# A change to a kernel

A Trainium2 kernel in raw Bass. Each change is traced through the code before it is run; then its result is given, and at the end why.

## The inputs

From the reference program:

~~~python
D_MODEL = 1024
BATCH = 1
SEQ = 256
DEPTH = 1
HEAD_DIM = 64
N_HEADS_TOTAL = D_MODEL // HEAD_DIM
N_HEADS_MOBA = N_HEADS_TOTAL // 2
N_HEADS_SWA = N_HEADS_TOTAL - N_HEADS_MOBA
N_KV_SWA = 2
GQA_GROUP = N_HEADS_SWA // N_KV_SWA
MIX_WIDTH = N_HEADS_TOTAL * HEAD_DIM
MOBA_BLOCK = 256
MOBA_TOPK = 3
MOBA_QCHUNK = 16
SWA_WINDOW = 128
N_BUCKETS = 32
MAX_DISTANCE = 128
D_FF = 4 * D_MODEL
EPS = 1e-6
W_A = N_HEADS_MOBA * HEAD_DIM
W_QB = N_HEADS_SWA * HEAD_DIM
W_KVB = N_KV_SWA * HEAD_DIM
D_IN = 3 * W_A + W_QB + 2 * W_KVB
MIX_WIDTH_2 = 256
CONV_K = 3
GMLP_GROUPS = 4
GMLP_CHUNK = 128
SB_HEADS = MIX_WIDTH_2 // HEAD_DIM
FOX_HEADS = MIX_WIDTH_2 // HEAD_DIM
Q_BLOCK = 128
N_BRANCH = 4
FFN_HIDDEN = -(-8 * D_MODEL // (3 * 256)) * 256
IN_SPLIT_SIZES = (MIX_WIDTH_2, MIX_WIDTH_2, MIX_WIDTH_2, 2 * MIX_WIDTH_2, MIX_WIDTH_2, MIX_WIDTH_2, MIX_WIDTH_2,
                  MIX_WIDTH_2, MIX_WIDTH_2, MIX_WIDTH_2, FOX_HEADS, N_BRANCH * D_MODEL)
def setup_inputs(seed=0):
    out = dict(first_inputs(seed))
    for name, value in second_inputs(seed + 1).items():
        if name != "x":
            out[name + "_2"] = value
    return out
def setup_inputs(seed=0):
    import zlib
    import numpy as np
    out = dict(_drawn_inputs(seed))
    spreads = {}
    factors = {'sinks': 6.327,
     'b1': 5.465,
     'b2': 8.0,
     'gmlp_ln_g_2': 6.344,
     'gmlp_ln_b_2': 26.21,
     'fox_q_norm_g_2': 8.0,
     'fox_k_norm_g_2': 8.0,
     'b_spatial_2': 3.483,
     'norm_ffn_g_2': 3.115}
    for name, (base, spread) in spreads.items():
        noise = np.random.default_rng([zlib.crc32(name.encode()), seed]).standard_normal(out[name].shape)
        drawn = base * np.exp(spread * noise) if base else spread * noise
        out[name] = __import__('jax').numpy.asarray(drawn.astype(out[name].dtype))
    for name, factor in factors.items():
        out[name] = (out[name] * factor).astype(out[name].dtype)
    return out
~~~

## The kernel

This version passes the check below. Parts that the changes do not touch are left out, as marked.

~~~python
import numpy as np
import concourse.bass as bass
from concourse import mybir
from contextlib import ExitStack
P = 128
ROWS = 256
RT = ROWS // P
D = 1024
KT = D // P
HD = 64
SCALE = HD ** -0.5
EPS = 1e-6
NEG = -1e30
BIG = 3e38
N_HEADS = 16
N_MOBA = 8
# ... lines 17 to 23 left out
D_FF = 4 * D
MIX = 256
FF2 = 2816
N_BRANCH = 4
UNIT = 1024
RING = 4
FIRST_RING = 6
AHEAD = 3
# ... lines 32 to 38 left out
C_GATE = C_F + 4
# ... lines 40 to 47 left out
U_PROJ2 = U_DOWN1 + D_FF // P
U_GB = U_PROJ2 + 22
U_OUT2 = U_GB + N_BRANCH * (KT + 2)
U_UP2 = U_OUT2 + KT
U_DOWN2 = U_UP2 + 2 * FF2 // P
U_END = U_DOWN2 + FF2 // P
ADA_FIRST = 2 * KT
# ... lines 55 to 57 left out
def ada_units_after(u):
    first = ADA_FIRST + sum(ada_after(v) for v in range(u))
# ... lines 60 to 69 left out
BIAS_AFTER = [5, 19]
# ... lines 71 to 83 left out
ROWS_OUT1, ROWS_DOWN1, ROWS_GATE0, ROWS_OUT2, ROWS_DOWN2 = 0, 1, 2, 10, 11
# ... lines 85 to 87 left out
N_IN1, N_Y1, N_FF1, N_Y2, N_MIX, N_FF2 = range(6)
RSTD_ORDER = [(N_IN1, 0), (N_IN1, 1), (N_Y1, 0), (N_FF1, 0), (N_Y1, 1), (N_FF1, 1),
              (N_Y2, 0), (N_MIX, 0), (N_Y2, 1), (N_MIX, 1), (N_FF2, 0), (N_FF2, 1)]
SQUARE_ORDER = [(n, r) for n in (N_IN1, N_FF1, N_MIX, N_FF2) for r in range(RT)]
X_PROJ1, X_UP1, X_PROJ2, X_OUT2, X_UP2 = range(5)
# ... lines 93 to 110 left out
def build_program(nc, a):
# ... lines 112 to 129 left out
    out_dram = a["out"][0].rearrange("(r p) n -> p r n", p=P)
    bias_dram = nc.dram_tensor("bias_by_distance", [N_HEADS, COPIES, DIST], f32, kind="Internal").ap()
    ctx = ExitStack()
    with ctx:
        def sb(name, shape, dt=f32, scope=ctx):
            return scope.enter_context(nc.sbuf_tensor(name, shape, dt))
        def sem(name):
            return ctx.enter_context(nc.semaphore(name))
        raw_align = sb("raw_align", [P, 480])
        raw = sb("raw", [P, RING, UNIT])
        wh = sb("wh", [P, RING, UNIT], f32r)
        wl = sb("wl", [P, RING, UNIT], f32r)
        xT = sb("xT", [P, KT, 2 * ROWS], f32r)
        x_eps = sb("x_rows", [P, RT, D + 16])[:, :, 0:D + 1]
        x = x_eps[:, :, 0:D]
        xr = sb("rows_tmp", [P, RT, D])
# ... lines 146 to 156 left out
        G1 = sb("G1", [P, D])
        G2 = sb("G2", [P, D])
        b2row = sb("b2row", [1, D])
        ident = sb("ident", [P, P])
        ones = sb("ones", [P, P])
# ... lines 162 to 165 left out
        mhalf = sb("mhalf", [P, 16])
# ... lines 167 to 180 left out
        ss = sb("ss", [P, 6, RT, 2])
        ms = sb("ms", [P, 6, RT])
        rstd = sb("rstd", [P, 6, RT])
# ... lines 184 to 202 left out
        with ExitStack() as s1:
            hid = sb("hid", [P, D_FF // P, 2 * ROWS], f32r, s1)
# ... lines 205 to 228 left out
        acc = [ctx.enter_context(nc.psum_tensor(f"acc{i}", [P, 512], f32)) for i in range(4)]
        aux = [ctx.enter_context(nc.psum_tensor(f"aux{i}", [P, 512], f32)) for i in range(4)]
        first_full = [sem(f"first_full{i}") for i in range(FIRST_RING)]
        raw_full = [sem(f"raw_full{i}") for i in range(RING)]
        rounded, split_ready, unit_done, rows_ready = sem("rounded"), sem("split_ready"), sem("unit_done"), sem("rows_ready")
# ... lines 234 to 246 left out
        ss_ready, rstd_ready, normed, resid = sem("ss_ready"), sem("rstd_ready"), sem("normed"), sem("resid")
# ... lines 248 to 263 left out
        ln_stat, ln_rstd_ready, vn_ready, gmix_done, yb_ready, yb_psum = (sem(n) for n in ("ln_stat", "ln_rstd_ready", "vn_ready", "gmix_done", "yb_ready", "yb_psum"))
        y_ready = sem("y_ready")
        xc_ready, conv_ready = sem("xc_ready"), sem("conv_ready")
        fx_stat, fx_rstd_ready, fx_normed, fx_psum, fxT_ready = (sem(n) for n in ("fx_stat", "fx_rstd_ready", "fx_normed", "fx_psum", "fxT_ready"))
        z_psum, z_abs, z_exp, z_ln, sp_made, sp_masked = (sem(n) for n in ("z_psum", "z_abs", "z_exp", "z_ln", "sp_made", "sp_masked"))
# ... lines 269 to 274 stand in the diff
        def raw_slot(r):
            return raw[:, r, :] if r < RING else raw_more[:, r - RING, :]
        def col_src(w, col):
            return w[:, :, col:col + P]
        def proj1_col(k):
# ... lines 280 to 290 left out
        def _(sp):
# ... lines 292 to 297 left out
            def slot_free(place):
                if place >= FIRST_RING:
                    kind, i = STREAM[place - FIRST_RING]
                    sp.wait_ge(ada_used if kind == "ada" else split_ready, i + 1)
            def free(u):
                sp.wait_ge(split_ready, u - RING + 1)
            for place, (kind, k) in enumerate(STREAM):
                slot_free(place)
                slot, done = raw_slot(place % FIRST_RING), first_full[place % FIRST_RING]
# ... lines 307 to 321 left out
                if kind == "w" and k in BIAS_AFTER:
                    sp.wait_ge(dist_stored, 16)
                    half = BIAS_AFTER.index(k)
# ... lines 325 to 357 left out
            for k, (form, col, g) in enumerate(PROJ2):
                free(U_PROJ2 + k)
                if form == "narrow":
                    sp.dma_start(slot2(U_PROJ2 + k), w_in2[:, 2 * g:2 * g + 2, col:col + 512]).then_inc(full(U_PROJ2 + k), 16)
                else:
                    sp.dma_start(slot8(U_PROJ2 + k), col_src(w_in2, col)).then_inc(full(U_PROJ2 + k), 16)
            for n in range(N_BRANCH):
                u0 = U_GB + n * (KT + 2)
                for k in range(KT + 2):
                    free(u0 + k)
                    if k < KT:
                        src = w_in2_rows[P * k:P * (k + 1), C_GATE + D * n:C_GATE + D * (n + 1)]
                    else:
                        src = w_branch[n, P * (k - KT):P * (k - KT + 1), :]
                    sp.dma_start(raw[:, slot_of(u0 + k), :], src).then_inc(full(u0 + k), 16)
                if n == 0:
                    sp.wait_ge(normed, 3 * RT)
                    sp.dma_start(G1[:, :], a["norm_ffn_g_2"][0].partition_broadcast(P)).then_inc(gain_loaded, 16)
            for k in range(KT):
                free(U_OUT2 + k)
                sp.dma_start(raw[:, slot_of(U_OUT2 + k), :], w_out2[P * k:P * (k + 1), :]).then_inc(full(U_OUT2 + k), 16)
            with sp.Fori(0, FF2 // P // 2) as i:
                for k in range(RING):
                    free(U_UP2 + RING * i + k)
                    sp.dma_start(slot8(U_UP2 + k), w_up2[:, :, bass.ds(2 * P * i + FF2 * (k % 2) + P * (k // 2), P)])\
                        .then_inc(full(U_UP2 + k), 16)
# ... lines 384 to 394 stand in the diff
            def link(ins):
                steps[0] += 1
                ins.then_inc(pool_step, 1)
                pool.wait_ge(pool_step, steps[0])
            def rsqrt(out, tmp, in_, scale, n, done):
                link(nc.gpsimd.tensor_scalar(tmp, in_, scale, EPS, ALU.mult, ALU.add))
                nc.gpsimd.tensor_tensor(out, tmp, mhalf[:, 0:n], ALU.pow).then_inc(done, 1)
            nc.gpsimd.memset(ada_sum[:, D * C_SC1:D * (C_SC1 + 1)], 0.0).then_inc(ada_zeroed, 1)
            link(nc.gpsimd.memset(ident[:, :], 0.0))
            nc.gpsimd.affine_select(out=ident[:, :], in_=ident[:, :], compare_op=ALU.not_equal, fill=1.0, base=0,
                                    pattern=[[-1, P]], channel_multiplier=1).then_inc(consts_made, 1)
            nc.gpsimd.memset(x_eps[:, :, D:D + 1], (EPS * D) ** 0.5)
# ... lines 407 to 428 left out
            def norm_rstd(n, r):
                mean = ss[:, n, r, 0:1]
                if n in (N_Y1, N_Y2):
                    mean = ms[:, n, r:r + 1]
                    squared = 4 * (N_Y1, N_Y2).index(n) + 2 * r
                    pool.wait_ge(bank_squared, squared + 1)
                    link(nc.gpsimd.tensor_scalar(mean, ss[:, n, r, 0:1], 1.0, EPS, ALU.mult, ALU.add))
                    pool.wait_ge(bank_squared, squared + 2)
                    link(nc.gpsimd.tensor_tensor(mean, mean, ss[:, n, r, 1:2], ALU.add))
                else:
                    pool.wait_ge(ss_ready, SQUARE_ORDER.index((n, r)) + 1)
                nc.gpsimd.tensor_tensor(rstd[:, n, r:r + 1], mean, mhalf[:, 0:1], ALU.pow).then_inc(rstd_ready, 1)
# ... lines 441 to 447 left out
            nc.gpsimd.tensor_tensor(G2[:, :], G2[:, :], xr[:, 1, :], ALU.mult).then_inc(gain_scaled, 1)
# ... lines 449 to 466 left out
            for p in range(2):
                for b in range(2):
                    pool.wait_ge(sp_made, 2 * p + b + 1)
                    diag = probs[:, b, 0:384].rearrange("p (b q) -> p b q", b=3)[:, 0:3:2, :]
                    nc.gpsimd.affine_select(out=diag, in_=diag, compare_op=ALU.is_gt, fill=0.0, base=0,
                                            pattern=[[0, 2], [1, P]], channel_multiplier=-1).then_inc(sp_masked, 1)
                for b in range(2):
                    pool.wait_ge(w_exped, 2 * p + b + 1)
# ... lines 475 to 482 stand in the diff
            def round_unit(full, raw_unit, wait_full, wait_free, s):
                act.wait_ge(full, wait_full)
                if wait_free is not None:
                    act.wait_ge(unit_done, wait_free)
                A(wh[:, s, :], raw_unit, ACT.Copy).then_inc(rounded, 1)
            def round_static(u):
                if u < U_END:
                    r, count = raw_place(u)
                    full = (first_full if u < U_UP1 else raw_full)[r]
                    round_unit(full, raw_slot(r), 16 * count, u - RING + 1 if u >= RING else None, slot_of(u))
            def round_looped(u0, i, k):
                s, count = raw_place(u0 + k)
                round_unit(raw_full[s], raw_slot(s), 16 * count + 16 * i, u0 + k - RING + 1 + RING * i, s)
            junk = [t[:, 0:D + 1] for t in (act_all, val_all)]
            def square_rows(n, r):
                A(junk[r if n == N_IN1 else 1], x_eps[:, r, :], ACT.Square, scale=D ** -0.5, accum_out=ss[:, n, r, 0:1]).then_inc(ss_ready, 1)
            def square_banks(n, r, rows, u_last):
                for c in range(2):
                    g = 2 * r + c
                    if g < 3:
                        act.wait_ge(rows_ready, 3 * rows + g + 1)
                    else:
                        act.wait_ge(unit_done, u_last + 1)
                    A(junk[0][:, 512 * c:512 * (c + 1)], acc[g][:, :], ACT.Square, scale=D ** -0.5, accum_out=ss[:, n, r, c:c + 1])\
                        .then_inc(bank_squared, 1)
            def from_transposed(t, r, kts, scale, bias=None):
                for kt in kts:
# ... lines 510 to 515 left out
                    src = aux[2 * r + kt // 4][:, P * (kt % 4):P * (kt % 4 + 1)]
# ... lines 517 to 529 left out
            def from_transposed_both(t, scale, bias, units):
                for kt in range(KT):
# ... lines 532 to 535 left out
                    A(tmpT[:, kt % 4, :], aux[kt // 2][:, ROWS * (kt % 2):ROWS * (kt % 2) + ROWS], ACT.Identity,
                      scale=scale[:, kt:kt + 1], bias=bias[:, kt:kt + 1]).then_inc(tmpT_done, 2)
# ... lines 538 to 574 left out
            for kt in range(KT):
                act.wait_ge(mod_psum, kt // 4 + 1)
                A(junk[0][:, P * kt:P * (kt + 1)], acc[kt // 4][:, P * (kt % 4):P * (kt % 4 + 1)], ACT.Identity,
                  accum_out=modT[:, M_SH1 + kt:M_SH1 + kt + 1]).then_inc(shift_summed, 1)
# ... lines 579 to 601 left out
            def exp_head(h):
                for r in range(RT):
                    act.wait_ge(scored, 2 * h + r + 1)
                    lo, n = (0, 128) if r == 0 else (129, 256)
# ... lines 606 to 610 left out
                    A(probs[:, b, lo:lo + n], logits[:, b, lo:lo + n], ACT.Exp, bias=nmax[:, h, r:r + 1], scale=-1.0,
                      accum_out=lsum[:, h, r:r + 1]).then_inc(exped, 1)
# ... lines 613 to 617 left out
            def copy_probsT(h):
# ... lines 619 to 622 left out
                src = aux[2] if h < N_HEADS else aux[1 + b]
# ... lines 624 to 661 left out
            with act.Fori(0, D_FF // P // RING) as i:
                for k in range(RING):
                    round_looped(U_UP1 + AHEAD, i, k)
                    act.wait_ge(unit_done, U_UP1 + k + 1 + RING * i)
                    act.wait_ge(hid_ready, RING * i + k + 1)
                    A(act_t[:, k, :], acc[k][:, 0:ROWS], ACT.Relu, bias=vT[:, bass.ds(V_B1 + k + RING * i, 1)]).then_inc(acc_free, 1)
                    act.wait_ge(acc_free, F_PROJ1 + k + 1 + RING * i)
                    A(hid[:, RING * i + k, 0:ROWS], act_t[:, k, :], ACT.Square).then_inc(hid_hi, 1)
                    if k == 1:
                        act.wait_ge(g2_used, i + 1)
                        act.dma_start(xr[:, 0, :], w_ada_rows[bass.ds(P * i, P), D * C_G2:]).then_inc(g2_full, 16)
            with act.Fori(0, D_FF // P // RING - 1) as i:
                for k in range(RING):
                    round_looped(U_DOWN1 + AHEAD, i, k)
            round_static(U_PROJ2 - 1)
            gain_rows(1)
            act.wait_ge(ws_psum, 1)
            A(wspT[:, :, :], aux[2][:, :].rearrange("p (g t) -> p g t", g=4), ACT.Copy).then_inc(ws_copied, 1)
            act.wait_ge(late_loaded, 16 * 6)
            A(wfh[:, :, :], wf[:, :, :], ACT.Copy).then_inc(wf_split, 1)
            square_banks(N_Y2, 0, ROWS_DOWN1, U_PROJ2 - 1)
            round_static(U_PROJ2)
            act.wait_ge(resid, 3)
            square_rows(N_MIX, 0)
            round_static(U_PROJ2 + 1)
# ... lines 687 to 695 stand in the diff
                    round_static(U_PROJ2 + k + AHEAD)
                act.wait_ge(unit_done, U_PROJ2 + k + 1)
                if k == 3:
                    for r in range(RT):
                        A(gu[:, r, :], acc[r][:, :], ACT.Gelu_apprx_tanh).then_inc(acc_free, 1)
                elif 4 <= k < 6:
                    A(sbT[:, k - 4, :], acc[k - 2][:, 0:ROWS], ACT.Copy, scale=SCALE).then_inc(acc_free, 1)
                elif 6 <= k < 8:
                    A(sbT[:, k - 4, :], acc[k - 6][:, 0:ROWS], ACT.Copy).then_inc(acc_free, 1)
                elif k == 11:
                    for r in range(RT):
                        A(svq[:, r, :], acc[2 + r][:, :], ACT.Copy).then_inc(acc_free, 1)
                elif k == 15:
                    for r in range(RT):
                        A(fkv[:, r, :], acc[r][:, :], ACT.Copy).then_inc(acc_free, 1)
                elif 16 <= k < 20:
                    A(cbc[:, k - 16, :], acc[(2, 3, 0, 1)[k - 16]][:, 0:ROWS], ACT.Copy).then_inc(acc_free, 1)
            def softplus_exps(p):
# ... lines 714 to 718 left out
                for b in range(2):
                    act.wait_ge(z_abs, 2 * p + b + 1)
                    A(logits[:, b, 0:384], logits[:, b, 0:384], ACT.Exp, scale=-1.0).then_inc(z_exp, 1)
# ... lines 722 to 725 left out
            for n in range(N_BRANCH):
                for k in range(KT + 2):
# ... lines 728 to 742 left out
                    for step, p in steps_at(ACT_STEPS, i):
# ... lines 744 to 764 left out
                        elif step == "FTQ" or step == "FTK":
# ... lines 766 to 768 left out
                            A(fT[:, 2 * s:2 * s + 2, :], aux[3 - s][:, :].rearrange("p (t n) -> p t n", t=2), ACT.Identity,
                              scale=gain).then_inc(fxT_ready, 1)
# ... lines 771 to 786 left out
                                copy_probsT(N_HEADS + 2 * p + b)
            from_transposed_plain(X_OUT2, 0)
            round_static(U_OUT2 + AHEAD)
            from_transposed_plain(X_OUT2, 1)
            for k in range(RING, KT):
# ... lines 792 to 803 stand in the diff
                    act.wait_ge(unit_done, U_UP2 + k + 1 + RING * i)
                    act.wait_ge(hid_ready, RING + D_FF // P + 2 * i + k // 2 - 1)
                    A(act_t[:, k, :], acc[k][:, ROWS:], ACT.Copy).then_inc(part_copied, 1)
                    if k % 2 == 1:
                        act.wait_ge(acc_free, F_PROJ2 + RING * i + k)
                        A(act_t[:, k - 1, :], val_t[:, k - 1, :], ACT.Silu).then_inc(silu_done, 1)
            for k in range(FF2 // P):
                round_static(U_DOWN2 + k + AHEAD)
        @block.vector
        def _(dve):
            V = nc.vector
            steps = [0]
            def link(ins):
                steps[0] += 1
                ins.then_inc(dve_step, 1)
                dve.wait_ge(dve_step, steps[0])
            def low_unit(wait, r, s):
                dve.wait_ge(rounded, wait)
                V.tensor_tensor(wl[:, s, :], raw_slot(r), wh[:, s, :].bitcast(f32), ALU.subtract).then_inc(split_ready, 1)
# ... lines 823 to 825 left out
            def split(dst, src, done):
                link(V.tensor_copy(dst[:, 0:ROWS], src))
                V.tensor_tensor(dst[:, ROWS:], src, dst[:, 0:ROWS].bitcast(f32), ALU.subtract).then_inc(done, 1)
            def normalise(n, r):
                dve.wait_ge(rstd_ready, RSTD_ORDER.index((n, r)) + 1)
                V.tensor_scalar(xr[:, r, :], x[:, r, :], rstd[:, n, r:r + 1], None, ALU.mult).then_inc(normed, 1)
            def scaled_rows(r, count):
                dve.wait_ge(gain_loaded, 16 * count)
                dve.wait_ge(dve_step, steps[0])
                dve.wait_ge(resid, 2 * RT + r + 1)
                link(V.tensor_tensor(xr[:, r, :], x[:, r, :], G1[:, :], ALU.mult))
            def normalise_scaled(n, r):
                dve.wait_ge(rstd_ready, RSTD_ORDER.index((n, r)) + 1)
                V.tensor_scalar(xr[:, r, :], xr[:, r, :], rstd[:, n, r:r + 1], None, ALU.mult).then_inc(normed, 1)
            def normalise_by_rows(n, r, count):
                dve.wait_ge(gain_loaded, 16 * count)
                dve.wait_ge(rstd_ready, RSTD_ORDER.index((n, r)) + 1)
                V.scalar_tensor_tensor(out=xr[:, r, :], in0=x[:, r, :], scalar=rstd[:, n, r:r + 1], in1=G1[:, :],
                                       op0=ALU.mult, op1=ALU.mult).then_inc(normed, 1)
            def low_columns(t, r, half):
                dve.wait_ge(tmpT_done, X_COUNT * t + KT * r + 4 * half + 4)
                hi, lo = (xT[:, 4 * half:4 * half + 4, o + P * r:o + P * (r + 1)] for o in (0, ROWS))
                V.tensor_tensor(lo, aux[2 * r + half][:, :].rearrange("p (t n) -> p t n", t=4), hi.bitcast(f32), ALU.subtract)\
                    .then_inc(xT_ready, 4)
            def split_columns(t, r, kts, n):
                for kt in kts[::n]:
                    dve.wait_ge(tmpT_done, X_COUNT * t + KT * r + kt + n)
                    src = tmpT[:, kt % 4:kt % 4 + n, P * r:P * (r + 1)]
                    hi, lo = (xT[:, kt:kt + n, o + P * r:o + P * (r + 1)] for o in (0, ROWS))
                    link(V.tensor_copy(hi, src))
                    V.tensor_tensor(lo, src, hi.bitcast(f32), ALU.subtract).then_inc(xT_ready, n)
            def split_both(t, units):
                for kt in range(0, KT, 2):
                    dve.wait_ge(tmpT_done, X_COUNT * t + 2 * kt + 4)
                    src, dst = tmpT[:, kt % 4:kt % 4 + 2, :], xT[:, kt:kt + 2, :]
                    link(V.tensor_copy(dst[:, :, 0:ROWS], src))
                    V.tensor_tensor(dst[:, :, ROWS:], src, dst[:, :, 0:ROWS].bitcast(f32), ALU.subtract).then_inc(xT_ready, 4)
                    if kt + 1 in units:
                        low_static(units[kt + 1])
            def gated(n, r, c, gain):
                dve.wait_ge(bank_squared, 4 * (N_Y1, N_Y2).index(n) + 2 * r + c + 1)
                cols = slice(512 * c, 512 * (c + 1))
                ins = V.tensor_tensor(xr[:, r, cols], acc[2 * r + c][:, :], gain[:, cols], ALU.mult)
                if c == 1:
                    link(ins)
            def gated_residual(n, r):
                dve.wait_ge(rstd_ready, RSTD_ORDER.index((n, r)) + 1)
                V.scalar_tensor_tensor(out=x[:, r, :], in0=xr[:, r, :], scalar=rstd[:, n, r:r + 1], in1=x[:, r, :],
                                       op0=ALU.mult, op1=ALU.add).then_inc(resid, 1)
            def plain_residual(r, rows, u_last, half_done=None):
                for c in range(2):
                    g = 2 * r + c
                    if g < 3:
                        dve.wait_ge(rows_ready, 3 * rows + g + 1)
                    else:
                        dve.wait_ge(unit_done, u_last + 1)
                    xs = x[:, r, 512 * c:512 * (c + 1)]
                    ins = V.tensor_tensor(xs, acc[g][:, :], xs, ALU.add)
                    if half_done is not None:
                        ins.then_inc(half_done, 1)
                    elif c == 1:
                        ins.then_inc(resid, 1)
# ... lines 888 to 893 stand in the diff
            V.tensor_copy(vT[:, 0:V_EARLY], aux[0][:, 0:V_EARLY]).then_inc(vec_ready, 1)
            dve.wait_ge(c_ready, 1)
            dve.wait_ge(ada_bias, 16)
            def ada(i):
                chunk, kt = divmod(i, KT)
# ... lines 899 to 902 left out
                sums = ada_sum[:, D * chunk:D * (chunk + 1)]
                V.scalar_tensor_tensor(out=sums, in0=raw_slot(place % FIRST_RING), scalar=cT[:, kt:kt + 1], in1=sums,
                                       op0=ALU.mult, op1=ALU.add).then_inc(ada_used, 1)
            for i in range(ADA_FIRST):
                ada(i)
            def sum_columns(dst, banks, count, halves=(0, 1)):
                for half in halves:
                    dve.wait_ge(mod_psum, count + half + 1)
# ... lines 911 to 914 left out
            V.scalar_tensor_tensor(out=A1[:, :], in0=modT[:, M_SC1:M_SC1 + KT], scalar=1.0, in1=vT[:, V_N0:V_N0 + KT],
                                   op0=ALU.add, op1=ALU.mult).then_inc(mod_ready, 1)
# ... lines 917 to 919 left out
            V.tensor_scalar(nsink[:, :], sinks[:, :], -1.0, None, ALU.mult).then_inc(nsink_made, 1)
# ... lines 921 to 925 left out
            def score_head(h, bias):
                b = h % 2
                bank = aux[b] if h < N_HEADS else (aux[0], aux[3])[b]
                first = nsink[:, h - N_MOBA:h - N_MOBA + 1] if N_MOBA <= h < N_HEADS else big[:, 0:1]
# ... lines 930 to 998 left out
            with dve.Fori(0, D_FF // P // RING) as i:
                for k in range(RING):
                    low_unit(U_UP1 + AHEAD + k + 1 + RING * i, slot_of(U_UP1 + AHEAD + k), slot_of(U_UP1 + AHEAD + k))
                    dve.wait_ge(acc_free, F_PROJ1 + k + 1 + RING * i)
                    V.tensor_tensor(val_t[:, k, :], act_t[:, k, :], act_t[:, k, :], ALU.mult).then_inc(hid_sq, 1)
# ... lines 1004 to 1009 left out
                V.scalar_tensor_tensor(out=G2[:, :], in0=xr[:, 0, :], scalar=cT[:, bass.ds(i, 1)], in1=G2[:, :],
                                       op0=ALU.mult, op1=ALU.add).then_inc(g2_used, 1)
            with dve.Fori(0, D_FF // P // RING - 1) as i:
                for k in range(RING):
                    low_unit(U_DOWN1 + AHEAD + k + 1 + RING * i, slot_of(U_DOWN1 + AHEAD + k), slot_of(U_DOWN1 + AHEAD + k))
            dve.wait_ge(wf_split, 1)
            V.tensor_tensor(wfl[:, :, :], wf[:, :, :], wfh[:, :, :].bitcast(f32), ALU.subtract).then_inc(wf_split, 1)
            V.tensor_scalar(gqs[:, :], vT[:, V_GQ:V_GQ + 1], SCALE, None, ALU.mult)
            dve.wait_ge(g_ready, 4)
            low_static(U_PROJ2 - 1)
            gated(N_Y2, 0, 0, G2)
            gated(N_Y2, 0, 1, G2)
            gated_residual(N_Y2, 0)
            low_static(U_PROJ2)
# ... lines 1024 to 1036 stand in the diff
            for k in range(22):
                if k >= 1:
                    low_static(U_PROJ2 + k + AHEAD)
                if k == 5:
                    for r in range(RT):
                        dve.wait_ge(acc_free, F_UP1 + r + 1)
                        link(V.bn_stats(bnst[:, r, :], gu[:, r, MIX:]))
                        V.bn_aggr(bnag[:, r, :], bnst[:, r, :]).then_inc(ln_stat, 1)
                if k == 7:
                    for r in range(RT):
                        dve.wait_ge(ln_rstd_ready, r + 1)
                        link(V.tensor_scalar(vn[:, r, :], gu[:, r, MIX:], bnag[:, r, 0:1], ln_rstd[:, r:r + 1],
                                             ALU.subtract, ALU.mult))
                        link(V.tensor_tensor(vn[:, r, :], vn[:, r, :], lng[:, :], ALU.mult))
                        V.tensor_tensor(vn[:, r, :], vn[:, r, :], lnb[:, :], ALU.add).then_inc(vn_ready, 1)
# ... lines 1052 to 1082 left out
            for n in range(N_BRANCH):
                for k in range(KT + 2):
# ... lines 1085 to 1087 left out
                    else:
                        for r in range(RT):
                            for g in (2 * r, 2 * r + 1):
# ... lines 1091 to 1094 left out
                                half = slice(512 * (g % 2), 512 * (g % 2) + 512)
# ... lines 1096 to 1104 left out
                    for step, p in steps_at(DVE_STEPS, i):
                        if step == "GMIX":
                            dve.wait_ge(gmix_done, 1)
                            for g in range(4):
                                cols = slice(HD * g, HD * (g + 1))
                                ins = V.scalar_tensor_tensor(out=yb[:, :, cols],
# ... lines 1111 to 1133 left out
                        elif step == "ARG":
                            for b in range(2):
                                dve.wait_ge(arg_psum, 2 * p + b + 1)
                                dve.wait_ge(z_copied, 2 * p + b + 1)
                                V.tensor_tensor(logits[:, b, 0:384], aux[1 + b][:, 0:384], z_sb[b], ALU.add).then_inc(arg_made, 1)
# ... lines 1139 to 1151 left out
            low_static(U_OUT2 + AHEAD - 1)
            merge(N_BRANCH - 1, 1)
            low_static(U_OUT2 + AHEAD)
            split_columns(X_OUT2, 0, range(4, KT), 4)
            split_columns(X_OUT2, 1, range(KT), 4)
            for k in range(RING, KT):
                low_static(U_OUT2 + k)
            plain_residual(0, ROWS_OUT2, U_UP2 - 1)
# ... lines 1160 to 1169 stand in the diff
            low_static(U_UP2 + 1)
            low_static(U_UP2 + 2)
            with dve.Fori(0, FF2 // P // 2) as i:
                for k in range(RING):
                    low_unit(U_UP2 + AHEAD + k + 1 + RING * i, slot_of(U_UP2 + AHEAD + k), slot_of(U_UP2 + AHEAD + k))
                    dve.wait_ge(part_copied, RING * i + k + 1)
                    V.tensor_tensor(val_t[:, k, :], acc[k][:, 0:ROWS], act_t[:, k, :], ALU.add).then_inc(acc_free, 1)
                    if k % 2 == 1:
# ... lines 1178 to 1180 left out
                        V.tensor_tensor(val_t[:, k, :], val_t[:, k, :], act_t[:, k - 1, :], ALU.mult).then_inc(gate_up_done, 1)
                        dve.wait_ge(gate_up_done, t + 1)
                        V.tensor_copy(hid[:, t, 0:ROWS], val_t[:, k, :]).then_inc(hid_sq, 1)
                        dve.wait_ge(hid_sq, D_FF // P + t + 1)
                        V.tensor_tensor(hid[:, t, ROWS:], val_t[:, k, :], hid[:, t, 0:ROWS].bitcast(f32),
# ... lines 1186 to 1193 stand in the diff
            def transpose(out, in_, n=P):
                return mm(out, in_, ident[0:n, 0:n], start=True, stop=True, is_transpose=True)
            def col_unit(u, wait, bank, moving, waits=None):
                s = slot_of(u)
                pe.wait_ge(split_ready, wait)
                for kt in range(KT):
                    if waits is not None:
                        pe.wait_ge(xT_ready, waits(kt))
                    w = slice(P * kt, P * (kt + 1))
                    hi, lo = moving[:, kt, 0:ROWS], moving[:, kt, ROWS:]
                    mm(bank[:, 0:ROWS], wh[:, s, w], hi, start=(kt == 0), stop=False)
                    mm(bank[:, 0:ROWS], wh[:, s, w], lo, start=False, stop=False)
                    ins = mm(bank[:, 0:ROWS], wl[:, s, w], hi, start=False, stop=(kt == KT - 1))
                ins.then_inc(unit_done, 1)
            def both_unit(u, wait, bank, moving, waits=None):
                s = slot_of(u)
                pe.wait_ge(split_ready, wait)
                for kt in range(KT):
                    if waits is not None:
                        pe.wait_ge(xT_ready, waits(kt))
                    w = slice(P * kt, P * (kt + 1))
                    mm(bank[:, :], wh[:, s, w], moving[:, kt, :], start=(kt == 0), stop=False, skip_group_check=True)
                    ins = mm(bank[:, 0:ROWS], wl[:, s, w], moving[:, kt, 0:ROWS], start=False, stop=(kt == KT - 1),
                             skip_group_check=True)
                ins.then_inc(unit_done, 1)
            def three(bank, still, r, s, cols, first, last):
                hi, lo = still[:, P * r:P * (r + 1)], still[:, ROWS + P * r:ROWS + P * (r + 1)]
                mm(bank, hi, wh[:, s, cols], start=first, stop=False)
                mm(bank, hi, wl[:, s, cols], start=False, stop=False)
                return mm(bank, lo, wh[:, s, cols], start=False, stop=last)
            def narrow_half(u, g, bank, still, r):
                s = slot_of(u)
                pe.wait_ge(split_ready, u + 1)
                for j in range(2):
                    ins = three(bank[:, :], still[:, 2 * g + j, :], r, s, slice(512 * j, 512 * (j + 1)),
                                g == 0 and j == 0, g == 3 and j == 1)
                return ins
            def narrow_unit(u, g, banks, still):
                narrow_half(u, g, banks[0], still, 0)
                narrow_half(u, g, banks[1], still, 1).then_inc(unit_done, 1)
            def wide_half(u, still, r, first, last, bank_wait=None):
                s = slot_of(u)
                pe.wait_ge(split_ready, u + 1)
                for g in (2 * r, 2 * r + 1):
                    if bank_wait is not None:
                        pe.wait_ge(bank_wait[0], bank_wait[1] + g + 1)
                    ins = three(acc[g][:, :], still, r, s, slice(512 * (g % 2), 512 * (g % 2) + 512), first, last)
                    if last and g < 3:
                        ins.then_inc(rows_ready, 1)
                return ins
            def wide_unit(u, still, first, last, bank_wait=None):
                wide_half(u, still, 0, first, last, bank_wait)
                wide_half(u, still, 1, first, last, bank_wait).then_inc(unit_done, 1)
            def wide_rows(u0, still, ks, r, first, last):
                for k in ks:
# ... lines 1249 to 1257 stand in the diff
            def to_columns_both(src, t, wait):
                for r in range(RT):
                    pe.wait_ge(wait, r + 1)
                    for kt in range(KT):
                        ins = transpose(aux[kt // 2][:, ROWS * (kt % 2) + P * r:ROWS * (kt % 2) + P * (r + 1)],
                                        src[:, r, P * kt:P * (kt + 1)])
# ... lines 1264 to 1267 left out
            def transpose_sums(chunk, banks):
                for t in range(KT):
                    lo = D * chunk + P * t
# ... lines 1271 to 1273 left out
            def sums_to_rows(sums):
                for half in range(2):
                    mm(aux[half][:, :], ones[:, :], sums[:, 512 * half:512 * (half + 1)], start=True, stop=True).then_inc(g_psum, 1)
            def spin(bank, n):
                for _ in range(n):
                    mm(bank[:, 0:ROWS], ident[:, :], upper[:, 0:ROWS], start=True, stop=True)
# ... lines 1280 to 1283 left out
            mm(aux[1][0:N_HEADS, 0:DIST], relw[:, :], onehot[:, :], start=True, stop=True).then_inc(dist_done, 1)
# ... lines 1285 to 1407 left out
            pe.wait_ge(resid, RT)
            spin(acc[0], 2)
            with pe.Fori(0, D_FF // P // RING) as i:
                for k in range(RING):
                    pe.wait_ge(acc_free, F_PROJ1 - RING + k + 1 + RING * i)
                    col_unit(U_UP1 + k, U_UP1 + k + 1 + RING * i, acc[k], xT, columns_ready(X_UP1) if k == 0 else None)
            n_hid = D_FF // P
            for k in range(n_hid - RING):
                pe.wait_ge(hid_ready, RING + k + 1)
                wide_unit(U_DOWN1 + k, hid[:, k, :], k == 0, False, (acc_free, F_UP1 - RING) if k == 0 else None)
                if k == n_hid // 2:
                    pe.wait_ge(late_loaded, 16 * 6)
                if n_hid // 2 <= k < n_hid // 2 + 4:
                    g = k - n_hid // 2
                    mm(acc[g][:, :], ones[0:1, 0:P], b2row[0:1, 512 * (g % 2):512 * (g % 2) + 512], start=False, stop=False)
            pe.wait_ge(gain_scaled, 2)
            sums_to_rows(G2)
            for g in range(4):
                ins = transpose(aux[2][:, P * g:P * (g + 1)], wsp[:, g, :])
            ins.then_inc(ws_psum, 1)
            pe.wait_ge(hid_ready, RING + n_hid)
            for r in range(RT):
                wide_rows(U_DOWN1, lambda k: hid[:, k, :], range(n_hid - RING, n_hid), r, None, n_hid - 1)
            pe.wait_ge(g_ready, 4)
# ... lines 1432 to 1438 stand in the diff
                    pe.wait_ge(xT_ready, X_COUNT * X_PROJ2 + KT * r + 2 * k + 2)
                    ins = narrow_half(U_PROJ2 + k, k, acc[r], xT, r)
                    if r == 0 and k == 2:
                        to_columns(xr, 1, X_PROJ2, normed, 2 * RT + 2)
                    if r == 1:
                        ins.then_inc(unit_done, 1)
            pe.wait_ge(resid, 2 * RT)
            for k in range(4, 22):
                u = U_PROJ2 + k
# ... lines 1448 to 1462 left out
                if k == 17:
                    pe.wait_ge(wf_split, 2)
                    pe.wait_ge(tmpT_done, X_COUNT * (X_PROJ2 + 1))
                    o = aux[1][0:4, 0:ROWS]
                    for kt in range(KT):
                        hi, lo = xT[:, kt, 0:ROWS], xT[:, kt, ROWS:]
# ... lines 1469 to 1472 left out
            for n in range(N_BRANCH):
                for k in range(KT + 2):
# ... lines 1475 to 1484 left out
                    else:
                        if k == KT:
                            done, count = ((conv_ready, 2), (y_ready, 2), (sb_ready, 2), (fox_ready, 2))[n]
                            pe.wait_ge(done, count)
                        wide_unit(u, yT[:, 2 * n + k - KT, :], k == KT, k == KT + 1, (sig_done, 4 * n) if k == KT else None)
                    for step, p in steps_at(PE_STEPS, i):
# ... lines 1491 to 1512 left out
                        elif step == "FTQ" or step == "FTK":
# ... lines 1514 to 1517 left out
                            for t in range(2):
                                for r in range(RT):
                                    src = (svq[:, r, 256 + P * t:256 + P * (t + 1)], fkv[:, r, P * t:P * (t + 1)])[s]
# ... lines 1521 to 1564 left out
            spin(aux[3], 2)
            to_columns(merged, 0, X_OUT2, merged_ready, 4 * (N_BRANCH - 1) - RT)
            spin(aux[3], 3)
            for r in range(RT):
                for k in range(RING):
                    if k % 4 == 0:
                        pe.wait_ge(xT_ready, X_COUNT * X_OUT2 + KT * r + 4)
                    ins = wide_half(U_OUT2 + k, xT[:, k, :], r, k == 0, False)
                    if r == 0 and k == 0:
                        to_columns(merged, 1, X_OUT2, merged_ready, 4 * (N_BRANCH - 1))
                    if r == 1:
# ... lines 1576 to 1588 stand in the diff
                    both_unit(U_UP2 + k, U_UP2 + k + 1 + RING * i, acc[k], xT, columns_ready(X_UP2) if k == 0 else None)
            n_hid = FF2 // P
            for k in range(n_hid - RING):
# ... lines 1592 to 1599 stand in the diff
    exact = N_BUCKETS // 2
    large = exact + (np.log(np.maximum(n, 1).astype(np.float32) / exact) / np.float32(np.log(MAX_DISTANCE / exact))
                     * (N_BUCKETS - exact)).astype(np.int32)
    bucket = np.where(n < exact, n, np.minimum(large, N_BUCKETS - 1))
    t = np.zeros((WMASK_ROW + 1, DIST), np.float32)
# ... lines 1605 to 1628 left out
~~~

## The check

Each version is built for the chip and then run in the instruction-level simulator with its race detector on. The run must end, and the outputs must be finite and agree with the reference within bounds. A version can fail by a data race, a semaphore race, a deadlock, NaN or inf, wrong values, a read of memory that it has not written, or a refusal by the build. The simulator fills memory that was never written with NaN and refuses most reads of bytes that still belong to an earlier tile. The race detector takes semaphore waits and drains, with what follows from them, as order. Queue order serves between TensorE's matmuls and transposes, except in the row-tile case below; on another engine it does not order a compute instruction's write after an earlier compute instruction's read, whatever the distance. It also counts as data races, when nothing orders them, two engines on one PSUM bank and 32-partition quadrant, reads included; two matmuls from different row tiles of one tiling mode into one bank and quadrant; and two Pool instructions in which different Q7 cores both read or both write the same 16 partitions, the cores being counted from each operand's start partition. A wait on an engine's compute instruction covers its earlier compute instructions. Most reads of SBUF or PSUM bytes last written under another tensor's name are refused, padding included.

## Change 1, to the kernel above

~~~diff
--- before.py
+++ after.py
@@ -269,6 +269,7 @@
         arg_psum, w_exped, w_masked, pvs_done, sb_ready, fox_ready = (sem(n) for n in ("arg_psum", "w_exped", "w_masked", "pvs_done", "sb_ready", "fox_ready"))
         dve_step, pool_step = sem("dve_step"), sem("pool_step")
         out_ready, out_done = sem("out_ready"), sem("out_done")
+        quarter_ready, resid_part, rows_scaled = sem("quarter_ready"), sem("resid_part"), sem("rows_scaled")
         block = ctx.enter_context(nc.Block())
         def slot_of(u):
             return u % RING
@@ -384,11 +385,11 @@
             for k in range(FF2 // P):
                 free(U_DOWN2 + k)
                 sp.dma_start(raw[:, slot_of(U_DOWN2 + k), :], w_down2[P * k:P * (k + 1), :]).then_inc(full(U_DOWN2 + k), 16)
-            for g in range(2 * RT):
-                sp.wait_ge(out_ready, g + 1)
-                cols = slice(512 * (g % 2), 512 * (g % 2) + 512)
-                sp.dma_start(out_dram[:, g // 2, cols], x[:, g // 2, cols]).then_inc(out_done, 16)
-            sp.wait_ge(out_done, 16 * 2 * RT)
+            pieces = [(0, 0, 512), (0, 512, D), (1, 0, 512), (1, 512, 768), (1, 768, D)]
+            for i, (r, lo, hi) in enumerate(pieces):
+                sp.wait_ge(out_ready, i + 1)
+                sp.dma_start(out_dram[:, r, lo:hi], x[:, r, lo:hi]).then_inc(out_done, 16)
+            sp.wait_ge(out_done, 16 * len(pieces))
         @block.gpsimd
         def _(pool):
             steps = [0]
@@ -475,8 +476,10 @@
                     diag = probsT[:, b, :].rearrange("p (b q) -> p b q", b=3)[:, 0:3:2, :]
                     nc.gpsimd.affine_select(out=diag, in_=diag, compare_op=ALU.is_gt, fill=0.0, base=0,
                                             pattern=[[0, 2], [1, P]], channel_multiplier=-1).then_inc(w_masked, 1)
-            for r in range(RT):
-                norm_rstd(N_FF2, r)
+            norm_rstd(N_FF2, 0)
+            pool.wait_ge(ss_ready, len(SQUARE_ORDER) + 1)
+            link(nc.gpsimd.tensor_tensor(ms[:, N_FF2, 1:2], ss[:, N_FF2, 1, 0:1], ss[:, N_FF2, 1, 1:2], ALU.add))
+            nc.gpsimd.tensor_tensor(rstd[:, N_FF2, 1:2], ms[:, N_FF2, 1:2], mhalf[:, 0:1], ALU.pow).then_inc(rstd_ready, 1)
         @block.scalar
         def _(act):
             A = nc.scalar.activation
@@ -687,9 +690,9 @@
             square_banks(N_Y2, 1, ROWS_DOWN1, U_PROJ2 - 1)
             round_static(U_PROJ2 + 2)
             high_columns(X_PROJ2, 0)
+            round_static(U_PROJ2 + 3)
             act.wait_ge(resid, 4)
             square_rows(N_MIX, 1)
-            round_static(U_PROJ2 + 3)
             high_columns(X_PROJ2, 1)
             for k in range(22):
                 if k >= 1:
@@ -792,12 +795,20 @@
                 round_static(U_OUT2 + k)
             act.wait_ge(resid, 5)
             square_rows(N_FF2, 0)
-            for k in range(AHEAD):
+            for k in range(AHEAD - 1):
                 round_static(U_UP2 + k)
             high_columns(X_UP2, 0)
-            act.wait_ge(resid, 6)
-            square_rows(N_FF2, 1)
+            for i, (done, count, lo, hi) in enumerate([(resid_part, 2, 0, 768), (resid, 6, 768, D + 1)]):
+                act.wait_ge(done, count)
+                A(junk[1][:, lo:hi], x_eps[:, 1, lo:hi], ACT.Square, scale=D ** -0.5, accum_out=ss[:, N_FF2, 1, i:i + 1])\
+                    .then_inc(ss_ready, 1)
+            act.wait_ge(rows_scaled, 1)
+            act.wait_ge(rstd_ready, RSTD_ORDER.index((N_FF2, 1)) + 1)
+            for half in range(2):
+                cols = slice(512 * half, 512 * (half + 1))
+                A(xr[:, 1, cols], xr[:, 1, cols], ACT.Copy, scale=rstd[:, N_FF2, 1:2]).then_inc(normed, 1)
             high_columns(X_UP2, 1)
+            round_static(U_UP2 + AHEAD - 1)
             with act.Fori(0, FF2 // P // 2) as i:
                 for k in range(RING):
                     round_looped(U_UP2 + AHEAD, i, k)
@@ -888,6 +899,15 @@
                     else:
                         steps[0] += 1
                         ins.then_inc(dve_step, 1)
+            def residual_in_parts(rows, u_last, quarters, part_done, part_count, all_done):
+                parts = [(acc[2], 0, rows_ready, 3 * rows + 3), (acc[3], 512, quarter_ready, quarters), (aux[3], 768, unit_done, u_last + 1)]
+                for i, (bank, lo, ready, count) in enumerate(parts):
+                    dve.wait_ge(ready, count)
+                    hi = min(lo + 512, D)
+                    xs = x[:, 1, lo:hi]
+                    V.tensor_tensor(xs, bank[:, 0:hi - lo], xs, ALU.add).then_inc(all_done if i == 2 else part_done, 1)
+                    if i == 1:
+                        dve.wait_ge(part_done, part_count)
             V.memset(ada_sum[:, D * C_SH1:D * (C_SH1 + 1)], 0.0).then_inc(ada_zeroed, 1)
             V.memset(val_t[:, :, :], 0.0).then_inc(hid_ready, RING)
             dve.wait_ge(vec_cols, 1)
@@ -1024,13 +1044,13 @@
             normalise_by_rows(N_MIX, 0, 2)
             low_static(U_PROJ2 + 1)
             gated(N_Y2, 1, 0, G2)
+            low_columns(X_PROJ2, 0, 0)
             gated(N_Y2, 1, 1, G2)
-            low_columns(X_PROJ2, 0, 0)
             gated_residual(N_Y2, 1)
             low_columns(X_PROJ2, 0, 1)
             low_static(U_PROJ2 + 2)
+            normalise_by_rows(N_MIX, 1, 2)
             low_static(U_PROJ2 + 3)
-            normalise_by_rows(N_MIX, 1, 2)
             low_columns(X_PROJ2, 1, 0)
             low_columns(X_PROJ2, 1, 1)
             V.memset(xcp[:, :, 0:2], 0.0)
@@ -1160,10 +1180,10 @@
             scaled_rows(0, 3)
             normalise_scaled(N_FF2, 0)
             low_static(U_UP2)
-            plain_residual(1, ROWS_OUT2, U_UP2 - 1)
-            scaled_rows(1, 3)
+            residual_in_parts(ROWS_OUT2, U_UP2 - 1, 1, resid_part, 2, resid)
+            dve.wait_ge(resid, 2 * RT + 2)
+            V.tensor_tensor(xr[:, 1, :], x[:, 1, :], G1[:, :], ALU.mult).then_inc(rows_scaled, 1)
             low_columns(X_UP2, 0, 0)
-            normalise_scaled(N_FF2, 1)
             low_columns(X_UP2, 0, 1)
             low_columns(X_UP2, 1, 0)
             low_columns(X_UP2, 1, 1)
@@ -1186,8 +1206,8 @@
                                         ALU.subtract).then_inc(hid_ready, 1)
             for k in range(FF2 // P):
                 low_static(U_DOWN2 + k + AHEAD)
-            for r in range(RT):
-                plain_residual(r, ROWS_DOWN2, U_END - 1, out_ready)
+            plain_residual(0, ROWS_DOWN2, U_END - 1, out_ready)
+            residual_in_parts(ROWS_DOWN2, U_END - 1, 2, out_ready, 4, out_ready)
         @block.tensor
         def _(pe):
             mm = nc.tensor.matmul
@@ -1249,9 +1269,21 @@
                     ins = wide_half(u0 + k, still(k), r, k == first, k == last)
                     if r == RT - 1:
                         ins.then_inc(unit_done, 1)
-            def to_columns(src, r, t, wait, count):
-                pe.wait_ge(wait, count)
+            def last_rows_bank2(u0, still, ks):
+                for k in ks:
+                    pe.wait_ge(split_ready, u0 + k + 1)
+                    ins = three(acc[2][:, :], still(k), 1, slot_of(u0 + k), slice(0, 512), False, k == ks[-1])
+                ins.then_inc(rows_ready, 1)
+            def last_rows_bank3(u0, still, ks):
+                for k in ks:
+                    ins = three(acc[3][:, 0:256], still(k), 1, slot_of(u0 + k), slice(512, 768), False, k == ks[-1])
+                ins.then_inc(quarter_ready, 1)
+                for k in ks:
+                    three(aux[3][:, 0:256], still(k), 1, slot_of(u0 + k), slice(768, D), k == ks[0], k == ks[-1]).then_inc(unit_done, 1)
+            def to_columns(src, r, t, wait, count, half_count=None):
                 for kt in range(KT):
+                    if kt % 4 == 0:
+                        pe.wait_ge(wait, count if kt or half_count is None else half_count)
                     ins = transpose(aux[2 * r + kt // 4][:, P * (kt % 4):P * (kt % 4 + 1)], src[:, r, P * kt:P * (kt + 1)])
                     if kt % 4 == 3:
                         ins.then_inc(nt_ready, 1)
@@ -1432,7 +1464,7 @@
             pe.wait_ge(ws_copied, 1)
             spin(aux[3], 2)
             to_columns(xr, 0, X_PROJ2, normed, 2 * RT + 1)
-            spin(aux[3], 4)
+            spin(aux[3], 2)
             pe.wait_ge(resid, RT + 1)
             for r in range(RT):
                 for k in range(4):
@@ -1576,13 +1608,15 @@
                         ins.then_inc(unit_done, 1)
             pe.wait_ge(xT_ready, X_COUNT * (X_OUT2 + 1))
             wide_rows(U_OUT2, lambda k: xT[:, k, :], range(RING, KT), 0, None, KT - 1)
-            wide_rows(U_OUT2, lambda k: xT[:, k, :], range(RING, KT - 1), 1, None, KT - 1)
+            wide_rows(U_OUT2, lambda k: xT[:, k, :], range(RING, KT - 2), 1, None, KT - 1)
+            last_rows_bank2(U_OUT2, lambda k: xT[:, k, :], (KT - 2, KT - 1))
             to_columns(xr, 0, X_UP2, normed, 3 * RT + 1)
-            wide_rows(U_OUT2, lambda k: xT[:, k, :], range(KT - 1, KT), 1, None, KT - 1)
-            spin(aux[3], 8)
-            to_columns(xr, 1, X_UP2, normed, 3 * RT + 2)
+            last_rows_bank3(U_OUT2, lambda k: xT[:, k, :], (KT - 2, KT - 1))
+            pe.wait_ge(resid, 5)
+            spin(acc[0], 5)
+            to_columns(xr, 1, X_UP2, normed, 3 * RT + 3, 3 * RT + 2)
             pe.wait_ge(resid, 3 * RT)
-            spin(acc[0], 2)
+            spin(acc[0], 1)
             with pe.Fori(0, FF2 // P // 2) as i:
                 for k in range(RING):
                     pe.wait_ge(acc_free, F_PROJ2 - RING + k + 1 + RING * i)
@@ -1592,8 +1626,9 @@
                 pe.wait_ge(hid_ready, RING + D_FF // P + k + 1)
                 wide_unit(U_DOWN2 + k, hid[:, k, :], k == 0, False, (acc_free, F_PROJ2 + 2 * n_hid - 4) if k == 0 else None)
             pe.wait_ge(hid_ready, RING + D_FF // P + n_hid)
-            for r in range(RT):
-                wide_rows(U_DOWN2, lambda k: hid[:, k, :], range(n_hid - RING, n_hid), r, None, n_hid - 1)
+            wide_rows(U_DOWN2, lambda k: hid[:, k, :], range(n_hid - RING, n_hid), 0, None, n_hid - 1)
+            last_rows_bank2(U_DOWN2, lambda k: hid[:, k, :], range(n_hid - RING, n_hid))
+            last_rows_bank3(U_DOWN2, lambda k: hid[:, k, :], range(n_hid - RING, n_hid))
 def bucket_table():
     dist = 255 - np.arange(DIST)
     n = np.maximum(dist, 0)
~~~

### Trace

1. Hunks in order.
   - New semaphores `quarter_ready`, `resid_part`, `rows_scaled`.
   - SP stores the output in five pieces gated by `out_ready`.
   - Pool sums two squares for (N_FF2, 1) into `ms`.
   - ACT: `round_static(U_PROJ2 + 3)` moves before `square_rows(N_MIX, 1)`; the N_FF2 row-1 square comes in two parts; ACT scales `xr[:, 1]`; the round of `U_UP2 + 2` moves later.
   - DVE: new `residual_in_parts`; PROJ2 steps reordered; row 1 before UP2 reworked; the final residual reworked.
   - PE: `last_rows_bank2`, `last_rows_bank3` (acc[2], acc[3], aux[3]); `to_columns` gains half waits; spins change; both output matmul tails change.

2. Stores. `plain_residual(0, ...)` raises `out_ready` to 1 and 2. The parts raise it to 3 (x columns 0:512), 4 (512:1024 from acc[3]) and 5 (768:1024 from aux[3]). Piece (1,512,768) waits 4 and piece (1,768,D) waits 5. The store at 4 touches 512:768 while the last add touches 768:1024, which are disjoint. `out_done` ends at 80 = 16*5.

3. Is the sum complete when the bank is split? For OUT2, acc[3] takes k=0..5 over 512 columns. `last_rows_bank3` adds k=6,7 to acc[3][:,0:256] only and puts k=6,7 of columns 768:D in aux[3][:,0:256], with start at k=6. For part 1, `hi = min(512+512, 1024)` = 1024, so all 512 columns of acc[3] are added, the partial second quarter included. Part 2 (lo 768) adds aux[3]. The values are complete. DOWN2 does the same with four units.

4. The second add rewrites x[768:]. `if i == 1: dve.wait_ge(part_done, part_count)` needs `resid_part` 2, or `out_ready` 4 in the tail (2+2). Both are met exactly after part 1, so the read-modify-write is ordered.

5. Does any flag or group rule break? Columns 256:512 of acc[3] never see `stop=True`, and `three` has no `skip_group_check`, unlike `both_unit`. The Trainium skill says that `last_mm` has no observable effect and that a synchronised read of a partial sum is allowed. aux[3]'s start clears only its own bank. No printed line shows a refusal; this stays a residual risk.

6. Counts at OUT2. `rows_ready` wants 3*10+3 = 33: row 0 gives 31 and 32, bank2 gives 33. For DOWN2: 34, 35, 36. `quarter_ready` reaches 1, then 2, as awaited. `unit_done`: row 1 increments for k=4,5 in `wide_rows`, and for 6,7 in the last quarter, so U_UP2 is reached only after the aux[3] group. The increment for k=6 comes after bank2, acc[3] and aux[3] have all read its slot, so `round_static(U_UP2 + 2)` (waits U_UP2-1) cannot overwrite a live slot.

7. Is aux[3] free when written? Its prior content was merged row 1, transposed for X_OUT2. PE waits `xT_ready, X_COUNT * (X_OUT2 + 1)`, and DVE reaches that through `tmpT_done`, which follows ACT's reads. In DOWN2 the prior readers are the X_UP2 column splits, and DVE's later `acc_free` and `hid_ready` increments cover them. After OUT2, `to_columns(xr, 1, ...)` writes aux[2] and aux[3] only after `normed` 8, raised by ACT after `rows_scaled`, which DVE raises after `resid` 6, its aux[3] read. Closed.

8. Do PE writes and DVE reads share a bank? DVE reads acc[2] while PE is on aux[0], aux[1] or acc[3]; it reads acc[3] while PE writes aux[3]; it reads aux[3] after all units while PE spins on acc[0]. `pe.wait_ge(resid, 5)` covers the earlier DVE reads of acc[0]. No collision.

9. xT hazard: ACT writes row-0 columns (0:128) for X_UP2 while `last_rows_bank3` reads `P * 1` columns (128:256, 384:512); DVE writes its row-0 columns (256:384) only after its `unit_done` wait. Row-0 reads precede the transposes whose `nt_ready` releases ACT. Row-1 columns are written only after later transposes. Disjoint or ordered.

10. Square parts. Part 0 waits `resid_part` 2 and reads 0:768, final by then; the DVE write in flight is 768:1024. Part 1 waits `resid` 6 and reads 768:1025 with the epsilon column once. `ss_ready` had 8 entries and now reaches 9; Pool waits 8+1 = 9. Pool writes `ms` before reading it, with `link` between. `rstd_ready` gets 11, then 12, matching index 11+1. The junk targets are disjoint pieces of `val_all`, and DVE's next `val_t` write follows ACT's `part_copied`.

11. `normed`: DVE reaches 6 after N_MIX and 7 for FF2 row 0; ACT gives 8 and 9. Could 8 be met by mixed order? ACT waits `rows_scaled`, issued after the DVE increment of 7, so the order is fixed. PE waits 8 for kt 0..3 (columns 0:512) and 9 for kt 4..7. `kt or half_count is None` selects correctly. Both copies scale by a [P,1] SBUF operand, which the Trainium skill's ScalarE activation-table page allows whatever the table.

12. Dropping `scaled_rows(1, 3)` drops its `dve_step` and gain waits. The gain wait stands in `scaled_rows(0, 3)` earlier on DVE; the new `resid` 6 wait covers the adds. Xr row 1's old readers (X_OUT2 transposes) are finished. `steps[0]` is not raised without a matching increment.

13. Cycle hunt at OUT2. PE's `to_columns(xr, 0)` needs `normed` 7, from DVE after rstd 11, from the ACT square after `resid` 5, from row-0 banks already issued. ACT rounding U_UP2 and U_UP2+1 needs units through U_OUT2+4 and +5, done before bank2. DVE then waits bank2, quarter and `unit_done`, all issued by PE without new splits. ACT waits Pool's 12, which needs only squares. `low_static(U_UP2 + 2)` follows ACT's later round and nothing before it needs it. No cycle.

14. PROJ2 reordering. DVE `low_columns(X_PROJ2, 0, 0)` needs ACT's high columns, reached after `round_static(U_PROJ2 + 2)`; that needs only finished units, and the PE transpose needs `normed` 5, already raised. ACT's round of U_PROJ2+3 needs all DOWN1 units, done. DVE normalises row 1 before `low_static(U_PROJ2 + 3)`; PE transposes row 1 at k=2, before needing unit 3. The link on `gated(..., 1, 1)` still covers half 0, and `gated_residual` follows it. No cycle or race.

15. DOWN2 tail: bank2 waits for splits through U_END; the last rounding needs `unit_done` U_END-4, met by the `wide_unit` loop. Closed.

16. Forecast: no certain fault emerges. The riskiest access is the reuse of aux[3] as a fourth-quarter accumulator, closed by the `xT_ready` wait before it and `normed` 8 after it. What remains is a possible group check on the partly stopped acc[3]. A pass is expected.

Verdict before the run: it passes the check (chance of passing: 82 in 100).

### Result

The version passed the check. It also gave the right result on a Trainium2 chip.

## Why change 1 passed

A near version failed with a data race:

~~~text
PsumBankConflict: PSUM bank conflict (core 0): DVE READ(acc3) and the earlier PE WRITE(acc3) both use PSUM bank 3, partitions 0-31, and nothing orders them: the earlier instruction is PE instruction #2992 and engine DVE is only synchronized with PE instructions through #2986.
Prior Instruction I-5790 :  PE Matmult out=[dt.float32@acc3_set+256:[[512, 128], [1, 256]]] in=[dt.float32r@wh_set+3840:[[4096, 128], [1, 256]], dt.float32r@xT_set+3968:[[4096, 128], [1, 128]]] start_tensor_calc=False stop_tensor_calc=True tile_size=(128, 128) tile_position=(0, 0)  update:S[unit_done]++1
[cut]
~~~

From that version to this one (the hunks that bear on the fault; 4 others are left out):

~~~diff
--- before.py
+++ after.py
@@ -900,11 +900,13 @@
                         steps[0] += 1
                         ins.then_inc(dve_step, 1)
-            def residual_in_parts(rows, u_last, quarters, part_done, all_done):
-                parts = [(2, 0, 512, rows_ready, 3 * rows + 3), (3, 512, 768, quarter_ready, quarters), (3, 768, D, unit_done, u_last + 1)]
-                for g, lo, hi, ready, count in parts:
+            def residual_in_parts(rows, u_last, quarters, part_done, part_count, all_done):
+                parts = [(acc[2], 0, rows_ready, 3 * rows + 3), (acc[3], 512, quarter_ready, quarters), (aux[3], 768, unit_done, u_last + 1)]
+                for i, (bank, lo, ready, count) in enumerate(parts):
                     dve.wait_ge(ready, count)
+                    hi = min(lo + 512, D)
                     xs = x[:, 1, lo:hi]
-                    V.tensor_tensor(xs, acc[g][:, lo % 512:lo % 512 + hi - lo], xs, ALU.add)\
-                        .then_inc(all_done if hi == D else part_done, 1)
+                    V.tensor_tensor(xs, bank[:, 0:hi - lo], xs, ALU.add).then_inc(all_done if i == 2 else part_done, 1)
+                    if i == 1:
+                        dve.wait_ge(part_done, part_count)
             V.memset(ada_sum[:, D * C_SH1:D * (C_SH1 + 1)], 0.0).then_inc(ada_zeroed, 1)
             V.memset(val_t[:, :, :], 0.0).then_inc(hid_ready, RING)
@@ -1274,12 +1276,9 @@
                 ins.then_inc(rows_ready, 1)
             def last_rows_bank3(u0, still, ks):
-                for q in range(2):
-                    for k in ks:
-                        ins = three(acc[3][:, 256 * q:256 * (q + 1)], still(k), 1, slot_of(u0 + k),
-                                    slice(512 + 256 * q, 768 + 256 * q), False, k == ks[-1])
-                        if q == 1:
-                            ins.then_inc(unit_done, 1)
-                        elif k == ks[-1]:
-                            ins.then_inc(quarter_ready, 1)
+                for k in ks:
+                    ins = three(acc[3][:, 0:256], still(k), 1, slot_of(u0 + k), slice(512, 768), False, k == ks[-1])
+                ins.then_inc(quarter_ready, 1)
+                for k in ks:
+                    three(aux[3][:, 0:256], still(k), 1, slot_of(u0 + k), slice(768, D), k == ks[0], k == ks[-1]).then_inc(unit_done, 1)
             def to_columns(src, r, t, wait, count, half_count=None):
                 for kt in range(KT):
@@ -1615,5 +1613,6 @@
             to_columns(xr, 0, X_UP2, normed, 3 * RT + 1)
             last_rows_bank3(U_OUT2, lambda k: xT[:, k, :], (KT - 2, KT - 1))
-            spin(aux[3], 5)
+            pe.wait_ge(resid, 5)
+            spin(acc[0], 5)
             to_columns(xr, 1, X_UP2, normed, 3 * RT + 3, 3 * RT + 2)
             pe.wait_ge(resid, 3 * RT)
~~~

The easiest place to break is row 1's second add, the one that reads `acc[3]`. Its DVE read can start while PE still has matmuls to run for columns 768 to 1023. The line that keeps it right is `three(aux[3][:, 0:256], still(k), 1, slot_of(u0 + k), slice(768, D), ...)`: while DVE reads `acc[3]` after `quarter_ready`, PE writes another bank.

The near version wrote that quarter to `acc[3][:, 256 * q:256 * (q + 1)]` with q = 1. Its message names PE instruction #2992, output `acc3_set+256`, `unit_done`++. `wh_set+3840` is slot 3, column 768, and `xT_set+3968` is kt 7, low half, row 1: the last matmul of OUT2. DVE was synchronized through #2986, six matmuls earlier, which is two units of three. The DVE read is likely the 512:768 add, waiting only on `quarter_ready`.

The deciding rule is in the check and the message: two engines on one PSUM bank and 32-partition quadrant need an order. The Trainium skill's PSUM page agrees, even for disjoint columns.

Two further lines complete it. `dve.wait_ge(part_done, part_count)` orders the two adds that both write x columns 768 to 1023. `pe.wait_ge(resid, 5)` with `spin(acc[0], 5)` keeps the spin off `aux[3]` and behind DVE's row-0 reads.

The trace in hindsight. The forecast was right. Step 8 decided it: DVE "reads acc[3] while PE writes aux[3]"; step 3 showed that the sum stays complete and step 4 that the twice-written columns are ordered. Recounted: `rows_ready` 31 to 36, `ss_ready` 9, `rstd_ready` 12, `normed` 7, 8, 9, and `out_done` 80 all agree. Steps 7 and 14 rested partly on the left-out bodies of `from_transposed_plain` and `high_columns`. The pass settles step 5's doubt: the build and the simulator accept reading `acc[3]` here, where columns 256 to 511 got no stop of their own but the bank's last matmul, on columns 0 to 255, had `stop=True`, and the chip gave the right result. The near version on a chip: not run.

To carry over. When a matmul tail is cut into column parts so that another engine can read the first part early, check that the parts still being written are in a different PSUM bank, and that partial sums left in the old bank are added exactly once with an ordered second write.
